# A change to a kernel

A Trainium2 kernel in Tile. Each change is traced through the code before it is run; then its result is given, and at the end why.

## The inputs

From the reference program:

~~~python
D_MODEL = 1024
BATCH = 1
SEQ = 1024
DEPTH = 1
HGRN_EXPAND = 128
HGRN_WIDTH = D_MODEL
HGRN_HEADS = HGRN_WIDTH // HGRN_EXPAND
HGRN_HEAD_V = HGRN_WIDTH // HGRN_HEADS
HGRN_CHUNK = 16
POOL_WINDOWS = (2, 4, 8, 16)
POOL_GROUPS = len(POOL_WINDOWS)
POOL_WIDTH = D_MODEL
POOL_GROUP_DIM = POOL_WIDTH // POOL_GROUPS
D_FF = 4 * D_MODEL
IN_COLS = 4 * HGRN_WIDTH + POOL_WIDTH + 2 * D_MODEL
DEEPNORM_ALPHA = (2.0 * DEPTH) ** 0.25
DEEPNORM_BETA = (8.0 * DEPTH) ** -0.25
LN_EPS = 1e-5
RMS_EPS = 1e-6
kernel_name = "hgrn2_multiscale_pool_gated_hybrid_deepnorm"
_drawn_inputs = setup_inputs
def setup_inputs(seed: int = 0) -> dict:
    key = jax.random.key(seed)
    ks = jax.random.split(key, 15)
    f32 = jnp.float32
    nrm = lambda k, s: jax.random.normal(k, s, f32)
    return {
        "x": nrm(ks[0], (BATCH, SEQ, D_MODEL)),
        "w_in": nrm(ks[1], (DEPTH, D_MODEL, IN_COLS)) * D_MODEL ** -0.5,
        "lb_logits": nrm(ks[2], (DEPTH + 1, HGRN_WIDTH)) * 0.5,
        "hgrn_norm_g": 1.0 + 0.05 * nrm(ks[3], (DEPTH, HGRN_WIDTH)),
        "w_a": nrm(ks[4], (DEPTH, HGRN_WIDTH, D_MODEL)) * HGRN_WIDTH ** -0.5,
        "w_pool": nrm(ks[5], (DEPTH, POOL_GROUPS, POOL_GROUP_DIM, POOL_GROUP_DIM)) * POOL_GROUP_DIM ** -0.5,
        "pool_scale": 1.0 + 0.05 * nrm(ks[6], (DEPTH, POOL_WIDTH)),
        "w_out": nrm(ks[7], (DEPTH, D_MODEL, D_MODEL)) * (D_MODEL ** -0.5) * DEEPNORM_BETA,
        "ln1_g": 1.0 + 0.05 * nrm(ks[8], (DEPTH, D_MODEL)),
        "ln1_b": 0.02 * nrm(ks[9], (DEPTH, D_MODEL)),
        "w_up": nrm(ks[10], (DEPTH, D_MODEL, D_FF)) * D_MODEL ** -0.5,
        "w_down": nrm(ks[11], (DEPTH, D_FF, D_MODEL)) * (D_FF ** -0.5) * DEEPNORM_BETA,
        "ln2_g": 1.0 + 0.05 * nrm(ks[12], (DEPTH, D_MODEL)),
        "ln2_b": 0.02 * nrm(ks[13], (DEPTH, D_MODEL)),
    }
def setup_inputs(seed=0):
    import zlib
    import numpy as np
    out = dict(_drawn_inputs(seed))
    spreads = {}
    factors = {'lb_logits': 6.24, 'hgrn_norm_g': 8.0, 'pool_scale': 4.593, 'ln1_b': 2.727, 'ln2_b': 2.755}
    for name, (base, spread) in spreads.items():
        noise = np.random.default_rng([zlib.crc32(name.encode()), seed]).standard_normal(out[name].shape)
        drawn = base * np.exp(spread * noise) if base else spread * noise
        out[name] = __import__('jax').numpy.asarray(drawn.astype(out[name].dtype))
    for name, factor in factors.items():
        out[name] = (out[name] * factor).astype(out[name].dtype)
    return out
~~~

## The kernel

This version passes the check below. Parts that the changes do not touch are left out, as marked.

~~~python
import math
from contextlib import ExitStack, contextmanager, nullcontext
import concourse.bass as bass
import concourse.tile as tile
from concourse import mybir
from concourse.masks import make_identity
from concourse._compat import with_exitstack
F32 = mybir.dt.float32
F32R = mybir.dt.float32r
U32 = mybir.dt.uint32
AF = mybir.ActivationFunctionType
ALU = mybir.AluOpType
_TC = dict(schedule_with_timeline_sim=True)
P = 128
S = 1024
D = 1024
FF = 4096
KT = D // P
HEADS = 8
HALF = 512
CH = HALF // P
# ... lines 22 to 39 left out
IDLE_PRODUCTS = (6, 3)
WINDOWS = (2, 4, 8, 16)
ALPHA = 2.0 ** 0.25
# ... lines 43 to 65 left out
):
    nc = tc.nc
    V, A, G, PE = nc.vector, nc.scalar, nc.gpsimd, nc.tensor
    x2, out2 = x[0], out[0]
    w_in, w_a, w_out, w_up, w_down, w_pool = (
        t[0] for t in (w_in, w_a, w_out, w_up, w_down, w_pool)
    )
    const = ctx.enter_context(tc.tile_pool(name="const", bufs=1))
    pp = ctx.enter_context(tc.tile_pool(name="pp", bufs=4, space=PSUM))
    hd = ctx.enter_context(tc.tile_pool(name="hd", bufs=1, space=bass.MemoryType.DRAM))
    stat = ctx.enter_context(tc.tile_pool(name="stat", bufs=1))
    pad = ctx.enter_context(tc.tile_pool(name="pad", bufs=1, side="right"))
    G.memset(pad.tile([P, 24], F32, name="pad_top"), 0.0)
# ... lines 79 to 81 left out
    def nm(s):
        seq[0] += 1
        return f"{s}_{seq[0]}"
    def act_tile():
        return act.tile([P, 2, HALF], F32R, tag="act", name=nm("act"))
    hg_tags = ["hg", "sc"]
    def ps_tile(tag="pj", bufs=4):
# ... lines 89 to 92 left out
    def f(t):
        return t.bitcast(F32)
# ... lines 95 to 100 left out
    def split_act(src):
        t = act_tile()
        hi, lo = t[:, 0], t[:, 1]
        A.copy(hi, src)
        V.tensor_sub(lo, src, f(hi))
        return hi, lo
    def split(src, tile_of):
        hi, lo = tile_of(), tile_of()
        A.copy(hi, src)
        V.tensor_sub(lo, src, f(hi))
        return hi, lo
    def split_into(t, src):
        hi = A.copy(t[:, 0], src)
        return V.tensor_sub(t[:, 1], src, f(t[:, 0])), hi
    ident = const.tile([P, P], F32, name="ident")
    make_identity(nc, ident)
    cmask = const.tile([P, 2, P], F32, name="cmask")
    G.memset(cmask, 1.0)
    G.affine_select(
# ... lines 120 to 122 left out
    for b in range(4):
        part = cmask[b * 32 : (b + 1) * 32, 1]
        G.affine_select(
# ... lines 126 to 128 left out
    eps_rms = const.tile([P, 1], F32, name="eps_rms")
    G.memset(eps_rms, RMS_EPS)
    eps_ln = const.tile([P, 1], F32, name="eps_ln")
    G.memset(eps_ln, LN_EPS)
    inv_n = const.tile([P, HALO], F32, name="inv_n")
    for i in range(HALO):
        G.memset(inv_n[:, i : i + 1], 1.0 / (i + 1))
    r = [None] * 8
    xp = {name: [None] * CH for name in ("a11", "a12", "a22", "s1", "s2", "s3", "s4")}
    made_last, made_hi, made_kp = {}, {}, {}
    @contextmanager
    def behind_parts(name):
        with tc.issue_after(made_last[name]), tc.issue_after(made_hi[name]):
            yield
    def transposed(tiles, off, kp, tag):
        ps = ps_tile(tag, 4 if tag == "pj" else 2)
        for c in range(CH):
            done = PE.transpose(ps[:, c * P : (c + 1) * P], tiles[c][:, off + kp * P : off + (kp + 1) * P], ident)
        return ps, done.ins
    def in_parts(name, kp, src):
        xp[name][kp] = act_tile()
        made_last[name], made_hi[name] = made_kp[name, kp] = [i.ins for i in split_into(xp[name][kp], src)]
    xt = [[None] * CH for _ in range(3)]
    def minus_sum(out, a, b):
        V.scalar_tensor_tensor(out, a, -1.0, b, ALU.mult, ALU.subtract)
    def first_tokens(name, *tags):
        for kp in range(CH):
# ... lines 156 to 168 stand in the diff
                V.tensor_add(a11[kp], s[kp], a11[kp])
            elif name == "s4":
                V.tensor_sub(a12[kp], a12[kp], s[kp])
            in_parts(name, kp, dict(s3=s, s2=s, s1=a11, s4=a12)[name][kp] if name != "a22" else ps)
            if name == "a22":
                V.tensor_sub(s[kp], ps, s[kp])
        return turned
    def prod(ps, w, name, first):
        wh, wl = w
        for k in range(CH):
            th, tl = xp[name][k][:, 0], xp[name][k][:, 1]
            with tc.high_priority(PRIO_WHOLE) if k else nullcontext():
                PE.matmul(ps, wh[:, k], th, start=first and k == 0, stop=False, skip_group_check=True)
            with tc.high_priority(PRIO_WHOLE):
                PE.matmul(ps, wh[:, k], tl, start=False, stop=False, skip_group_check=True)
                PE.matmul(ps, wl[:, k], th, start=False, stop=k == CH - 1, skip_group_check=True)
    def block_tile(shape=(CH, P)):
        return wq.tile([P, *shape], F32, tag="raw", name=nm("raw"), bufs=6)
    def wide_block(src, kh, c, t):
        rows_of = src[kh * HALF : (kh + 1) * HALF, :].rearrange("(k p) c -> p k c", p=P)
        done = nc.sync.dma_start(out=t, in_=rows_of[:, :, c : c + t.shape[2]])
        return t, done
    def wide_blocks(src, c1, tile_of):
        raw = [wide_block(src, kh, c1, tile_of().rearrange("p k n c -> p k (n c)"))[0] for kh in range(2)]
        return [raw[kh][:, :, n * P : (n + 1) * P] for kh in range(2) for n in range(2)]
    def loaded_blocks(src, c1, c2, done=None):
        raw = {}
        for i in ((0, 0), (1, 0), "t", (0, 1), (1, 1)):
            raw[i] = block_tile(), None
            if i != "t":
                raw[i] = wide_block(src, i[0], (c1, c2)[i[1]], raw[i][0])
        if done is not None:
            done.append(raw[1, 1][1])
        return [raw[i][0] for i in ((0, 0), (0, 1), (1, 0), (1, 1), "t")]
    def w_tile():
        return wq.tile([P, CH, P], F32R, tag="w", name=nm("w"), bufs=NW)
    hi_of, lo_of, last_act, last_add = [], [], [None], [None]
    def w_part(src):
        hi, lo = w_tile(), w_tile()
        hi_of.append(A.copy(hi, src).ins)
        lo_of.append(V.tensor_sub(lo, src, f(hi)).ins)
        return hi, lo
# ... lines 211 to 214 left out
    def noted(i):
        last_act[0] = i.ins
# ... lines 217 to 227 left out
    def c_tile(short=None):
        return spare.pop() if spare else c_wide(short)[:, HALO:]
# ... lines 230 to 233 left out
    def pair(raw, rooms, takes, pz_tag="pj", twin=False, pc_tag="pj", turned=False):
        b11, b12, b21, b22, t = raw if len(raw) == 5 else (*raw, None)
        c, ps = {}, {}
# ... lines 237 to 246 left out
        def t3():
# ... lines 248 to 250 left out
        def t2():
# ... lines 252 to 255 left out
        def make_t2():
            if turned:
                minus_sum(b12, c["t"], b11)
            else:
                V.tensor_add(b12, c["t"], b11)
        def t4():
# ... lines 262 to 268 left out
        def t1():
# ... lines 270 to 274 left out
        def p1(w):
# ... lines 276 to 278 left out
        def p2(w):
# ... lines 280 to 283 left out
        def p7(w):
# ... lines 285 to 290 left out
        def p6(w):
# ... lines 292 to 296 left out
        def p4(w):
# ... lines 298 to 301 left out
        def p5(w):
# ... lines 303 to 305 left out
        def p3(w):
# ... lines 307 to 309 left out
        def t0():
            return w_part(b11)
        def b_21():
            return w_part(b21)
        def b_22():
            return w_part(b22)
        middle = (
            ((t3, p7), (t4, p4), (t2, p6), (t1, p5)) if twin else ((t2, p6), (t3, p7), (t1, p5), (t4, p4))
        )
        return tuple(
            ((operand,), ((operand, product),)) for operand, product in ((t0, p1), (b_21, p2), *middle, (b_22, p3))
        )
    turning = [iter(())]
    def run(*pairs, made=(), behind=()):
        for i, steps in enumerate(zip(*pairs)):
# ... lines 325 to 327 left out
            with tc.issue_after(made_last[behind[i]]) if behind and behind[i] else nullcontext():
                ws = [{operand: operand() for operand in operands} for operands, _ in steps]
            for n in range(len(ws[0])):
                if made_now:
                    made_now.pop(0)()
                for w, (_, products) in zip(ws, steps):
# ... lines 334 to 340 left out
    def run_ahead(steps):
        for (operand,), ((_, product),) in steps:
            w = operand()
            finish_pending()
            def product_and_turn(product=product, w=w):
                product(w)
                next(turning[0], None)
            pending.append(product_and_turn)
    def run_second(pairs, third):
# ... lines 350 to 356 stand in the diff
            (later("s4", after="s1"),), (),
        )
        behind = (None, "s3", None, None, None)
        run(*(p[2 : 3] for p in pairs), made=made, behind=behind)
        run(third[:1])
        run(*(p[3 : 5] for p in pairs), made=made[1:], behind=behind[1:])
        run(third[1:2])
        run(*(p[5 :] for p in pairs), made=made[3:], behind=behind[3:])
    def row_tile():
        return w_tile().rearrange("p k c -> p (k c)")
    def dram(name, width=HALF):
        return hd.tile([P, width], F32, tag=name, name=name)
    vd = [[dram(f"v{u}_{nh}", CH * HALF) for nh in range(2)] for u in range(2)]
# ... lines 370 to 386 stand in the diff
        x_rows = [xr.tile([P, CH, D], F32, name=f"x{u}", bufs=1) for u in range(2)]
        for t in range(8):
            r[t] = x_rows[t // CH][:, t % CH]
        xt[:] = (
            [xr.tile([P, HALF], F32, name=f"xt{i}", bufs=1) for i in range(CH)],
            [r[c][:, :HALF] for c in range(CH)], [r[c][:, HALF:] for c in range(CH)],
        )
        def load_x(u, w):
            rows_of = x2[u * HALF : (u + 1) * HALF, w].rearrange("(t p) c -> p t c", p=P)
            return nc.sync.dma_start(out=x_rows[u][:, :, w], in_=rows_of)
        def act_rows():
            return [f(act_tile()) for _ in range(2)]
        def wide_rows():
            return [xr.tile([P, CH, HALF], F32, tag="b", name=nm("b"), bufs=1)]
        def raw_tile_rows():
            return [block_tile((1, HALF)) for _ in range(4)]
        def load_block(tiles, kh, nh, ks=None):
            n = CH // len(tiles)
            for i, t in enumerate(tiles):
                k0, k1 = ks or (i * n, i * n + n)
                rows_of = w_in[kh * HALF + k0 * P : kh * HALF + k1 * P, 2 * D + nh * HALF : 2 * D + (nh + 1) * HALF]
# ... lines 408 to 410 left out
        blocks = b11, b22, b21, b12 = wide_rows(), raw_tile_rows(), act_rows(), act_rows()
        for k0, k1 in ((0, 1), (1, 2), (2, 4)):
            load_x(0, slice(k0 * P, k1 * P))
            load_block(b11, 0, 0, (k0, k1))
        load_x(0, slice(HALF, D))
        load_block(b21, 1, 0)
        load_x(1, slice(0, HALF))
        load_block(b22, 1, 1)
        load_block(b12, 0, 1)
        last_x = load_x(1, slice(HALF, D))
        b11, b22, b21, b12 = (rows_of_block(t) for t in blocks)
        def parts(rows):
            return [split(row, row_tile) for row in rows]
        def three(ps, w, name, k, c, first):
            t = slice(c * P, (c + 1) * P)
            th, tl = xp[name][k][:, 0, t], xp[name][k][:, 1, t]
            PE.matmul(ps, th, w[k][0], start=first, stop=False, skip_group_check=True)
            PE.matmul(ps, th, w[k][1], start=False, stop=False, skip_group_check=True)
            PE.matmul(ps, tl, w[k][0], start=False, stop=k == CH - 1, skip_group_check=True)
# ... lines 430 to 439 left out
                ps = ps_tile("hg", 2)
# ... lines 441 to 453 left out
        def copied(rooms, room):
            def take(c, ps):
                rooms[c] = room()
                A.copy(rooms[c], ps)
# ... lines 458 to 461 left out
        def take_p4(c, ps):
            c21[c] = r[CH + c][:, HALF:]
            taken["a22", c] = V.tensor_add(c21[c], c22[c], ps).ins
        def take_p6(c, ps):
            made_last["p6"] = taken["s2", c] = V.tensor_add(c21[c], c21[c], ps).ins
# ... lines 467 to 475 left out
        def first_turned(kp, tag):
            banks[kp], done = transposed(r[:CH], 0, kp, tag)
            in_parts("a11", kp, banks[kp])
            return done
        def row_parts(kp, behind):
            lo_done, hi_done = made_kp["a11", behind]
            with tc.issue_after(lo_done), tc.issue_after(hi_done):
                w.extend(parts([b11[kp]]))
        def first_products(k, cs):
            th, tl = xp["a11"][k][:, 0], xp["a11"][k][:, 1]
            for t, wk in ((th, w[k][0]), (th, w[k][1]), (tl, w[k][0])):
                for c in cs:
                    done = PE.matmul(
# ... lines 489 to 491 left out
            return done.ins
        def bank_copied(kp):
            A.copy(xt[0][kp], banks[kp])
        idle_products(IDLE_PRODUCTS[0])
        w += parts(b11[:1])
        turned = first_turned(0, "tr")
        with tc.issue_after(turned):
            done = idle_products(IDLE_PRODUCTS[1])
        with tc.issue_after(done):
            done = first_products(0, (0, 1))
        with tc.issue_after(done):
# ... lines 503 to 510 stand in the diff
            first_turned(2, "hg")
            row_parts(2, 2)
            first_turned(3, "hg")
            bank_copied(0)
            row_parts(3, 3)
            first_products(1, (2, 3))
        for kp in range(1, CH):
            bank_copied(kp)
        with behind_parts("a11"):
            V.tensor_max(lb, prm[:, 0:8], prm[:, 8:16])
            V.tensor_sub(e01[:, 0:8], prm[:, 0:8], lb)
            V.tensor_sub(e01[:, 8:16], prm[:, 8:16], lb)
            A.activation(e01, e01, AF.Exp)
            V.tensor_add(lb, e01[:, 0:8], e01[:, 8:16])
            V.reciprocal(lb, lb)
            V.tensor_mul(lb, lb, e01[:, 0:8])
            V.tensor_scalar(one_lb, lb, -1.0, 1.0, ALU.mult, ALU.add)
            g_neg = e01[:, 0:8]
            V.tensor_scalar_mul(g_neg, g_col, -1.0)
        done = first_products(2, range(CH))
        with tc.issue_after(done):
            first_tokens("a12", "tr")
# ... lines 533 to 536 left out
        with behind_parts("a11"):
            w = parts(b21)
        second_tokens("s3", "tr")
        by_rows(w, "a12", take_p2)
        with behind_parts("a12"):
            for k in range(CH):
                V.tensor_sub(b22[k], b22[k], b12[k])
            w = parts(b22)
        second_tokens("a22", "tr")
        c22_rooms = iter(r[CH:])
        by_rows(w, "s3", copied(c22, lambda: next(c22_rooms)[:, :HALF]))
        with behind_parts("s3"):
            for k in range(CH):
                V.tensor_add(b22[k], b22[k], b11[k])
                V.tensor_sub(b21[k], b21[k], b22[k])
            w = parts(b21)
        second_tokens("s2")
        by_rows(w, "a22", take_p4)
        with behind_parts("a22"):
            w = parts(b22)
        with tc.issue_after(taken["a22", 1]):
            second_tokens("s1")
        onto_chain(w, "s2", False, take_p6)
        with tc.issue_after(taken["a22", 1]):
            for k in range(CH):
                V.tensor_sub(b12[k], b12[k], b11[k])
            w = parts(b12)
        with behind_parts("s2"):
            again = wide_rows()
            load_block(again, 1, 1)
            b22 = rows_of_block(again)
        with tc.issue_after(taken["s2", 1]):
            second_tokens("s4")
        onto_chain(w, "s1", False, take_p5)
        with behind_parts("s1"):
            w = parts(b22)
        onto_chain(w, "s4", False, take_p3)
    od = [[dram(f"o{h}_{u}") for u in range(2)] for h in range(HEADS)]
    ogd = [[dram(f"og{h}_{u}") for u in range(2)] for h in range(HEADS)]
    gad = [[dram(f"ga{j}_{u}") for u in range(2)] for j in range(8)]
    gbd = [[dram(f"gb{j}_{u}") for u in range(2)] for j in range(8)]
    pod = [[dram(f"po{j}_{u}") for u in range(2)] for j in range(8)]
# ... lines 579 to 584 stand in the diff
            nc.sync.dma_start(out=raw[k], in_=src[(k2 + k) * P : (k2 + k + 1) * P, cc * HALF : (cc + 1) * HALF])
        return raw
    def loaded(src, tile_of):
        t = tile_of()
        nc.sync.dma_start(out=t, in_=src)
        return t
    last_load = [None]
    def o_operand(name, queue=None):
        where = dict(a11=lambda kp: od[kp][0], a12=lambda kp: od[kp + CH][0], a22=lambda kp: od[kp + CH][1])
        for kp in range(CH):
            src = where[name](kp) if name in where else osd[name][kp]
            xp[name][kp] = act_tile()
            t = c_tile()
            load = (queue or nc.sync).dma_start(out=t, in_=src)
            if queue is None:
                last_load[0] = load.ins
            split_into(xp[name][kp], t)
    FIRST = {(0, 0): ("s3", "s2", "s4"), (0, 1): ("s1",), (1, 0): (), (1, 1): ()}
    ONTO = {(0, 0): (), (0, 1): ("s3", "s2", "s4"), (1, 0): ("s4",), (1, 1): ("s2", "s1", "s4")}
    def put_output(h, u, t):
        right, kp = divmod(h, CH)
        if (right, u) != (0, 1):
            nc.sync.dma_start(out=od[h][u], in_=t)
        for name in FIRST[right, u]:
            nc.sync.dma_start(out=osd[name][kp], in_=t)
        for name in ONTO[right, u]:
            nc.gpsimd.dma_start(out=osd[name][kp], in_=t, accum_op=ALU.add)
    hg_scope = ExitStack()
    hgp = hg_scope.enter_context(tc.tile_pool(name="hgp", bufs=1, reuse_waits="tile"))
    mg_scope = ExitStack()
    with tc.tile_pool(name="tmp", bufs=1, side="right", reuse_waits="tile") as tmp:
        starts = hgp.tile([P, NB // 2, SUB], F32, name="starts")
        G.memset(starts, 0.0)
        G.memset(starts[:, :, 0:1], 1.0)
        att = hgp.tile([P, CH, P], F32, name="att")
        G.memset(att, 0.0)
# ... lines 621 to 624 left out
        RINGS = dict(q=3, f=4, og=1, v=2, tA=2, tH=2, st=2)
        def tt(tag, dtype=F32):
            pool = tmp if tag in ("q", "f", "og", "v") else hgp
            return pool.tile([P, HALF], dtype, tag=tag, name=nm(tag), bufs=RINGS.get(tag, 1))
        def small(tag, shape, bufs=2):
            n = math.prod(shape[1:])
            t = hgp.tile([P, max(n, LINE)], F32, tag=tag, name=nm(tag), bufs=bufs)[:, :n]
# ... lines 632 to 659 left out
        def values(h, u):
            src = vd[u][h // CH].rearrange("p (c d) -> p c d", d=HALF)[:, :, h % CH * P : (h % CH + 1) * P]
            return loaded(src, lambda: tmp.tile([P, CH, P], F32, tag="v", name=nm("v"), bufs=RINGS["v"]))
# ... lines 663 to 688 left out
        held, pool_parts = [None, None], []
        def pool_products():
            def ring(*tags):
                tags = list(tags)
                def tile(dtype=F32):
                    tags.append(tags.pop(0))
                    return tt(tags[-1], dtype)
                return tile
            pod_tile, w_tiles = ring("tA", "tA", "st", "st", "tH", "tH"), ring("tD", "tE", "tF", "og")
# ... lines 698 to 704 left out
            def parts(g, u, raw, pods):
                with behind_weight():
# ... lines 707 to 709 left out
                    for t in pods:
                        hi, lo = row_tile(), row_tile()
# ... lines 712 to 730 left out
                    ps = ps_tile("tr", 2)
# ... lines 732 to 747 left out
        def pooled(g):
            j, win = 2 * g, WINDOWS[g]
            def mean(c, u):
# ... lines 751 to 810 left out
        class Half:
# ... lines 812 to 893 left out
                pt = ps_tile("tr", 2)
# ... lines 895 to 898 left out
            def scores(self):
# ... lines 900 to 903 left out
                for c in range(CH):
                    for b in range(4):
                        lo = c * P + b * 32
                        score(place(c, b), lo, self.kc[:, lo : lo + 32], self.qc[:, lo : lo + 32])
                for c in range(CH):
                    for b in (0, 2):
                        lo = c * P + b * 32
# ... lines 911 to 928 left out
                ds = ps_tile("hg", 2)
# ... lines 930 to 940 left out
            def outputs(self):
                self.og = loaded(ogd[self.h][self.u], lambda: tt("og"))
                o = ps_tile("hg", 2)
# ... lines 944 to 950 left out
                for c in range(CH):
                    A.activation(on[:, chunk(c)], o[:, chunk(c)], AF.Square, accum_out=ss[:, c : c + 1])
                A.activation(ss, ss, AF.Sqrt, bias=eps_rms, scale=1.0 / P)
                V.reciprocal(ss, ss)
                self.o, self.root = o, ss
            def scale_outputs(self):
                with behind_act():
                    for c in range(CH):
                        w = chunk(c)
                        A.activation(self.on[:, w], self.o[:, w], AF.Copy, scale=self.root[:, c : c + 1])
            def turn_outputs(self):
                pt = ps_tile("tr", 2)
                for c in range(CH):
                    PE.transpose(pt[:, chunk(c)], self.on[:, chunk(c)], ident)
                gain = (g_neg if self.u else g_col)[:, self.h : self.h + 1]
                V.scalar_tensor_tensor(self.og, pt, gain, self.og, ALU.mult, ALU.mult)
                put_output(self.h, self.u, self.og)
        def recurrence():
# ... lines 969 to 976 left out
            for n in range(2 * HEADS + 1):
# ... lines 978 to 993 left out
                            old.turn_outputs()
                        if now:
                            now.states()
                        if nxt:
                            nxt.load()
                    else:
                        next(pieces, None)
                    yield
# ... lines 1002 to 1012 stand in the diff
                else:
                    dict(gates=gates, pooled=pooled, output_gates=output_gates)[what](j)
            finish_pending()
            stream = pool_products()
            next(stream)
            for j, counts in POOL_AFTER.items():
                turning[0] = beside(stream, counts)
                gates(j)
# ... lines 1021 to 1024 left out
        hg_scope.close()
        hg_tags.append("sc")
        mg = mg_scope.enter_context(tc.tile_pool(name="mg", bufs=1, reuse_waits="tile"))
        def mg_tile(tag, bufs):
            return lambda: (pk[0] if tag == "ga" else mg).tile([P, HALF], F32, tag=tag, name=nm(tag), bufs=bufs)
        pk, free_halves = [], []
        def half_act():
            if not free_halves:
                t = f(act_tile())
                free_halves.extend((t[:, 0], t[:, 1]))
            return free_halves.pop(0)
        def gated(j, u, park):
            def take(src):
                with tc.issue_after(last_load[0]):
                    t = merged[u][j] = loaded(gad[j][u], mg_tile("ga", 8) if park else half_act)
                    more = loaded(pbd[j][u], mg_tile("gb", 2))
                V.tensor_mul(t, t, src)
                V.tensor_add(t, t, more)
            return take
        def mg_raw():
            return mg.tile([P, CH, 2, P], F32, tag="raw", name=nm("raw"), bufs=3)
        def a_pair(p):
            cols = 2 * p * P, (2 * p + 1) * P
            raw = loaded_blocks(w_a, *cols) if p in (0, 3) else wide_blocks(w_a, cols[0], mg_raw)
            if p == 1:
                raw[0], _ = wide_block(w_a, 0, cols[0], block_tile())
# ... lines 1051 to 1069 stand in the diff
            t = act_tile()
# ... lines 1071 to 1095 stand in the diff
            if i == 0:
                with behind_weight(-3):
                    o_operand(names[1], nc.gpsimd)
            elif names[i + 1]:
                o_operand(names[i + 1])
            run(*(p[i : i + 1] for p in two))
        with tc.issue_after(pool_parts[0]), tc.issue_after(pool_parts[1]):
            o_operand("a11", nc.gpsimd)
        for i in range(2):
            step(i)
    pk_scope = ExitStack()
    pk.append(pk_scope.enter_context(tc.tile_pool(name="pk", bufs=1, side="right", reuse_waits="tile")))
# ... lines 1108 to 1141 stand in the diff
            out.append(tile_of())
            nc.scalar.dma_start(out=out[-1], in_=src.to_broadcast([P, D]))
# ... lines 1144 to 1161 stand in the diff
                PE.matmul(ps, xh[:, w], wh, start=fresh and k == 0, stop=False, skip_group_check=True)
# ... lines 1163 to 1214 stand in the diff
    def down_rows(b, out):
        rows_of = w_down[b * M * 2 * P : (b + 1) * M * 2 * P, :].rearrange("(n s p) c -> s p n c", s=2, p=P)
        def load(s, n, behind):
            with tc.issue_after(behind.ins):
                nc.sync.dma_start(out=out[s][:, n : n + 2], in_=rows_of[s][:, n : n + 2])
        return [lambda behind, s=s, n=n: load(s, n, behind) for s in range(2) for n in range(0, M, 2)]
    with tc.tile_pool(name="up", bufs=1, side="right", reuse_waits="tile") as up:
        n_c[0] = 0
        def c_wide(short=None):
            n_c[0] += 1
            pool, n = ((ca, 4), (up, 4), (ca, 4), (up, 4), (wq, 2))[n_c[0] % 5]
            return pool.tile([P, HALF + 2 * HALO], F32, tag="c", name=nm("c"), bufs=n)[:, : HALO + HALF]
        def up_raw_tile():
            return up.tile([P, CH, 2, P], F32, tag="raw", name=nm("raw"), bufs=2)
        def relu2(t, src):
            A.activation(t, src, AF.Relu)
            A.activation(t, t, AF.Square)
            return t
        def units(i, raw):
# ... lines 1234 to 1236 left out
            def take(n):
                def take(src):
                    h[n] = relu2(c_tile() if n == 1 else src, src)
                return take
            def last(src):
                take(1)(src)
                h11, h12, h21, h22 = h
                s1 = c_tile()
# ... lines 1245 to 1250 left out
                s2 = c_tile()
                V.tensor_sub(s2, s1, h11)
                put(2, s2)
                s4 = c_tile()
                V.tensor_sub(s4, h12, s2)
                put(1, h12)
                put(6, s4)
            return pair(raw, (c_tile,) * 3, (take(0), last, take(2), take(3)), "hg", i < 2, "tr" if i == 2 else "pj")
        blocks = loaded_blocks(w_up, 0, P), wide_blocks(w_up, 2 * P, up_raw_tile)
# ... lines 1260 to 1266 stand in the diff
            nc.sync.dma_start(out=raw[2 * kh + n], in_=rows_of)
        third = units(2, raw)
        with tc.issue_after(turned[1]):
            run(pairs[1][:1])
        with tc.issue_after(turned[3]):
            run(pairs[1][1:2])
        run_second(pairs, third)
        spare[:] = [*xt[2], *(r[t][:, HALF:] for t in range(CH, 8))]
# ... lines 1275 to 1289 stand in the diff
        dh = [high_low(act_tile) for _ in range(4)]
        dw = [high_low(act_tile) for _ in range(4)]
        t1, t2 = f(act_tile()), [f(act_tile()) for _ in range(2)]
        touched, h_load = set(), []
        def turn(ring):
            ring.append(ring.pop(0))
            return ring[-1]
        def add_to(t, n, ps):
            y = r[t][:, n * HALF : (n + 1) * HALF]
            if (t, n) not in touched:
                V.scalar_tensor_tensor(y, y, ALPHA, ps, ALU.mult, ALU.add)
                touched.add((t, n))
# ... lines 1302 to 1305 left out
        def parts(hi, lo, src):
            A.copy(hi, src)
            V.tensor_sub(lo, src, f(hi))
            return hi, lo
        steps = (
            ("p1", 0, 1, True, (0, 0)), ("p7", 5, 0, True, (1, 1)), ("p6", 2, 1, False, (1, 0)),
            ("p4", 3, 0, False, (1, 0)), ("p5", 4, 1, False, (1, 1)), ("p3", 6, 1, False, (0, 1)),
            ("p2", 1, 0, True, (0, 0)),
        )
        NBLK = NP // M
        banks = [[ps_tile() for _ in range(CH)], [ps_tile(tag, 2) for tag in ("hg", "hg", "tr", "tr")]]
        ws = ws0
        def down_operands(b, name, slot):
            ops = []
            for g in range(2):
                h, (hh, hl), (wh, wl) = turn(hf), turn(dh), turn(dw)
                for p in range(2):
                    h_load[:] = [nc.sync.dma_start(out=h[:, p], in_=hid[b * M + g * 2 + p][slot])]
                b11, b12, b21, b22 = quarters(ws, g)
                if name == "p7":
                    V.tensor_sub(t2[g], b22, b12)
                elif name == "p6":
                    V.tensor_add(t2[g], t2[g], b11)
                elif name == "p4":
                    V.tensor_sub(t2[g], b21, t2[g])
                elif name == "p5":
                    V.tensor_sub(t1, b12, b11)
                src = dict(p1=b11, p2=b21, p7=t2[g], p6=t2[g], p4=t2[g], p5=t1, p3=b22)[name]
                ops.append((*parts(hh, hl, h), *parts(wh, wl, src)))
            return ops
        def down_tile(ops, chain, fresh, c):
            ps = banks[1 - chain][c]
            w = slice(c * P, (c + 1) * P)
# ... lines 1339 to 1350 left out
        name, slot, chain, fresh, (u, nh) = steps[0]
        ops = down_operands(0, name, slot)
        done = [(c, down_tile(ops, chain, fresh, c)) for c in range(CH)]
        ops = down_operands(0, *steps[1][:2])
        load_y(0)
        for c, ps in done:
            add_to(c, nh, ps)
    def last_norm(t):
        mv = stat.tile([P, 4], F32, tag="lmv", name=nm("lmv"), bufs=4)
        junk = dr.tile([P, D], F32, tag="junk", name=nm("junk"))
        A.activation(junk, r[t], AF.Copy, accum_out=mv[:, 3:4])
        A.activation(mv[:, 0:1], mv[:, 3:4], AF.Copy, scale=-1.0 / D)
        A.activation(junk, r[t], AF.Square, bias=mv[:, 0:1], accum_out=mv[:, 1:2])
# ... lines 1364 to 1368 left out
    def end_norm(t, mv, z, *parts):
        y, junk = r[t], dr.tile([P, D], F32, tag="junk", name=nm("junk"))
        V.tensor_scalar(mv[:, 2:3], mv[:, 0:1], mv[:, 1:2], -1.0 / D, ALU.add, ALU.mult)
        A.activation(junk, y, AF.Square, bias=mv[:, 2:3], accum_out=mv[:, 3:4])
# ... lines 1373 to 1379 left out
    dr = ctx.enter_context(tc.tile_pool(name="dr", bufs=1, side="right", reuse_waits="tile"))
    hf.append(dr.tile([P, 2, HALF], F32, tag="hf", name=nm("hf")))
# ... lines 1382 to 1388 left out
                t = fw.tile([P, M, 2, HALF], F32R, tag="draw", name=nm("dx"), bufs=2)
                ring[:0] = [(t[:, n], t[:, n + 1]) for n in (0, 2)]
        for i, (name, slot, chain, fresh, (u, nh)) in enumerate(steps):
# ... lines 1392 to 1394 left out
                ws_nxt = [(fw if b % 2 else dr).tile([P, M, D], F32, tag="draw", name=nm("draw"), bufs=2) for _ in range(2)]
# ... lines 1396 to 1399 left out
                g2, b2 = ln_params(lambda: dr.tile([P, D], F32, tag="ln", name=nm("ln"), bufs=2), ln2_g, ln2_b)
# ... lines 1401 to 1413 left out
    sums = [stat.tile([P, 4], F32, tag="lmv", name=nm("lmv"), bufs=4) for _ in range(CH)]
    for i, c in ((0, 0), (0, 1), (1, 0), (1, 1), (0, 2), (1, 2), (0, 3), (1, 3)):
        _, _, chain, fresh, (_, nh) = ends[i]
        ps = down_tile(ops[i], chain, fresh, c)
# ... lines 1418 to 1427 left out
def kernel(**inputs):
# ... lines 1429 to 1435 left out
    for name in _INS:
        a = _np.ascontiguousarray(inputs[name])
        arrays[f"in_{name}_dram"] = a
        args.append(nc.dram_tensor(f"in_{name}_dram", a.shape, _mybir.dt.from_np(a.dtype), kind="ExternalInput").ap())
    for i, (shape, dtype) in enumerate(_OUTS):
        dt = _mybir.dt.from_np(_np.dtype(dtype))
        args.append(nc.dram_tensor(f"out_{i}_dram", shape, dt, kind="ExternalOutput").ap())
# ... lines 1443 to 1447 left out
~~~

## The check

Each version is built for the chip and then run in the instruction-level simulator with its race detector on. The run must end, and the outputs must be finite and agree with the reference within bounds. A version can fail by a data race, a semaphore race, a deadlock, NaN or inf, wrong values, a read of memory that it has not written, or a refusal by the build. The simulator fills memory that was never written with NaN and refuses most reads of bytes that still belong to an earlier tile. Tile gives a tile its slot at its first write; tiles of one tag take their slots in the order in which the code first writes them, while other ready work may be reordered; a deadlock over slots is found when the kernel is built. The race detector takes semaphore waits and drains, with what follows from them, as order. Queue order serves between TensorE's matmuls and transposes, except in the row-tile case below; on another engine it does not order a compute instruction's write after an earlier compute instruction's read, whatever the distance. It also counts as data races, when nothing orders them, two engines on one PSUM bank and 32-partition quadrant, reads included; two matmuls from different row tiles of one tiling mode into one bank and quadrant; and two Pool instructions in which different Q7 cores both read or both write the same 16 partitions, the cores being counted from each operand's start partition. A wait on an engine's compute instruction covers its earlier compute instructions. Most reads of SBUF or PSUM bytes last written under another tensor's name are refused, padding included.

## Change 1, to the kernel above

~~~diff
--- before.py
+++ after.py
@@ -156,13 +156,28 @@
             ps, _ = transposed(r[:CH], HALF if name == "a12" else 0, kp, tags[kp % len(tags)])
             in_parts(name, kp, ps)
             A.copy(xt[name == "a12"][kp], ps)
-    def second_tokens(name, *tags):
+    def normed(out, ps, col):
+        return A.activation(out, ps, AF.Identity, bias=bias_of[col], scale=gain_of[col])
+    def first_normed(name, *tags):
+        right = name == "a12"
+        for kp in range(CH):
+            ps, _ = transposed(r[:CH], HALF * right, kp, tags[kp % len(tags)])
+            t, x = act_tile(), xt[right][kp]
+            xp[name][kp] = t
+            made_hi[name] = normed(t[:, 0], ps, CH * right + kp).ins
+            normed(x, ps, CH * right + kp)
+            made_last[name] = V.tensor_sub(t[:, 1], x, f(t[:, 0])).ins
+    def second_tokens(name, *tags, normal=False):
         a11, a12, s = xt
         turned = []
         for kp in range(CH):
             if name in ("s3", "a22"):
                 ps, done = transposed(r[CH:], HALF if name == "a22" else 0, kp, tags[kp % len(tags)])
                 turned.append(done)
+                if normal:
+                    t = s[kp] if name == "s3" else c_tile()
+                    normed(t, ps, kp + CH * (name == "a22"))
+                    ps = t
             if name == "s3":
                 V.tensor_sub(s[kp], a11[kp], ps)
             elif name == "s1":
@@ -350,7 +365,7 @@
         def later(name, tag=None, after=None):
             def made():
                 with tc.issue_after(made_last[after]) if after else nullcontext():
-                    second_tokens(name, tag)
+                    second_tokens(name, tag, normal=True)
             return made
         made = (
             (lambda: None, later("a22", "tr")), (later("s2", after="s3"),), (later("s1", after="s2"),),
@@ -370,17 +385,20 @@
     ca = ctx.enter_context(tc.tile_pool(name="ca", bufs=4, reuse_waits="tile"))
     wq = w_scope.enter_context(tc.tile_pool(name="wq", bufs=1, side="right", reuse_waits="tile"))
     with tc.tile_pool(name="xr", bufs=8, side="right", reuse_waits="tile") as xr:
-        prm_r = xr.tile([32, P], F32, tag="prm", name="prm_r", bufs=1)
+        prm_r = xr.tile([48, P], F32, tag="prm", name="prm_r", bufs=1)
         nc.scalar.dma_start(out=prm_r[0:16, :], in_=lb_logits.rearrange("l (j p) -> (l j) p", p=P))
         nc.scalar.dma_start(out=prm_r[16:24, :], in_=hgrn_norm_g[0].rearrange("(j p) -> j p", p=P))
         nc.scalar.dma_start(out=prm_r[24:32, :], in_=pool_scale[0].rearrange("(j p) -> j p", p=P))
-        prm = const.tile([P, 32], F32, name="prm")
+        nc.scalar.dma_start(out=prm_r[32:40, :], in_=ln1_g[0].rearrange("(j p) -> j p", p=P))
+        nc.scalar.dma_start(out=prm_r[40:48, :], in_=ln1_b[0].rearrange("(j p) -> j p", p=P))
+        prm = const.tile([P, 48], F32, name="prm")
         ps = ps_tile("hg", 2)
         def idle_products(n):
             for _ in range(n):
                 done = PE.matmul(ps[:, P : 2 * P], ident, ident, start=True, stop=True)
             return done.ins
         g_col, pscale = prm[:, 16:24], prm[:, 24:32]
+        gain_of, bias_of = ([prm[:, n + k : n + k + 1] for k in range(KT)] for n in (32, 40))
         lb = const.tile([P, 8], F32, name="lb")
         one_lb = const.tile([P, 8], F32, name="one_lb")
         e01 = const.tile([P, 16], F32, name="e01")
@@ -503,8 +521,8 @@
             first_turned(1, "tr")
             row_parts(1, 0)
             first_products(0, (2, 3))
-            done = PE.transpose(ps[:, 0:32], prm_r, ident[0:32, 0:32]).ins
-        V.tensor_copy(prm, ps[:, 0:32])
+            done = PE.transpose(ps[:, 0:48], prm_r, ident[0:48, 0:48]).ins
+        V.tensor_copy(prm, ps[:, 0:48])
         with tc.issue_after(done):
             done = first_products(1, (0, 1))
         with tc.issue_after(done):
@@ -579,6 +597,9 @@
     pbd = [[dram(f"pb{j}_{u}") for u in range(2)] for j in range(8)]
     osd = {name: [dram(f"{name}_{kp}") for kp in range(CH)] for name in ("s1", "s2", "s3", "s4")}
     merged = [[None] * KT for _ in range(2)]
+    out_td = {name: [dram(f"w{name}_{k}") for k in range(CH)] for name in ("t1", "t2", "t3", "t4")}
+    def out_rows_of(kh, nh):
+        return [w_out[k * P : (k + 1) * P, nh * HALF : (nh + 1) * HALF] for k in range(kh * CH, kh * CH + CH)]
     def raw_rows(src, k2, cc):
         raw = [block_tile((HALF,)) for _ in range(2)]
         for k in range(2):
@@ -1002,11 +1023,26 @@
                 for _ in pieces:
                     pass
                 now, old = nxt, now
+        def out_sums(k, *tags):
+            rooms = [tt(tag) for tag in tags]
+            for t, (kh, nh) in zip(rooms, ((0, 1), (1, 1), (0, 0), (1, 0))):
+                nc.sync.dma_start(out=t, in_=out_rows_of(kh, nh)[k])
+            b12, b22, b11, b21 = rooms
+            V.tensor_sub(b22, b22, b12)
+            V.tensor_sub(b12, b12, b11)
+            V.tensor_add(b11, b22, b11)
+            V.tensor_sub(b21, b21, b11)
+            for name, t in (("t3", b22), ("t1", b12), ("t2", b11), ("t4", b21)):
+                nc.gpsimd.dma_start(out=out_td[name][k], in_=t)
         inputs = [None] * HEADS
         head_inputs(0, (None, None, "p6", None, None, None, None))
+        out_sums(0, "tH", "tH", "st", "st")
+        out_sums(1, "tA", "tA", "tE", "tD")
         with tc.manual_schedule(engines={mybir.EngineType.PE}):
             turns = turning[0] = recurrence()
             output_gates(0)
+            for k in (2, 3):
+                out_sums(k, "tH", "tH", "st", "st")
             for what, j in ORDER:
                 if what == "inputs":
                     head_inputs(j)
@@ -1051,19 +1087,15 @@
             room = mg_tile("room", 6)
             takes = [gated(2 * p + i, u, p < 2) for u in range(2) for i in range(2)]
             return pair(raw, (room, room, room), takes, "hg", True, turned=True)
-        def out_rows(kh, nh, tile_of):
-            return [
-                loaded(w_out[k * P : (k + 1) * P, nh * HALF : (nh + 1) * HALF], tile_of)
-                for k in range(kh * CH, kh * CH + CH)
-            ]
         def split_tokens(srcs):
             return [split_act(t) for t in srcs]
         def split_rows(srcs, tile_of):
             made = []
-            for t in srcs:
-                hi, lo = tile_of()
+            for src in srcs:
+                t, (hi, lo) = c_tile(), tile_of()
+                nc.gpsimd.dma_start(out=t, in_=src)
                 A.copy(hi, t)
-                G.tensor_sub(lo, t, f(hi))
+                V.tensor_sub(lo, t, f(hi))
                 made.append((hi, lo))
             return made
         def act_parts():
@@ -1071,25 +1103,16 @@
             return t[:, 0], t[:, 1]
         def tokens(u, kh):
             return merged[u][kh * CH : kh * CH + CH]
-        out_ops, b_rows = {}, {}
+        out_ops = {}
         def split_a11():
             out_ops["p1"] = [split_tokens(tokens(0, 0))]
+        def make_s3():
             for k in range(CH):
-                G.tensor_sub(merged[1][k], merged[0][k], merged[1][k])
+                V.tensor_sub(merged[1][k], merged[0][k], merged[1][k])
         def split_b11():
-            b_rows["b11"] = out_rows(0, 0, c_tile)
-            out_ops["p1"].append(split_rows(b_rows["b11"], act_parts))
-        def make_t3_t1():
-            b12, b22 = b_rows["t1"], b_rows["t3"] = [out_rows(kh, 1, half_act) for kh in range(2)]
-            for k in range(CH):
-                G.tensor_sub(b22[k], b22[k], b12[k])
-                G.tensor_sub(b12[k], b12[k], b_rows["b11"][k])
-        def make_t2():
-            b_rows["t2"] = b_rows["b11"]
-            for t, t3 in zip(b_rows["t2"], b_rows["t3"]):
-                G.tensor_add(t, t3, t)
-        def split_t2():
-            out_ops["p6"] = [split_rows(b_rows["t2"], act_parts)]
+            out_ops["p1"].append(split_rows(out_rows_of(0, 0), act_parts))
+        def split_b21():
+            out_ops["p2"] = [split_rows(out_rows_of(1, 0), act_parts)]
         names = ("a11", "a12", "s3", "a22", "s2", "s1", "s4", None)
         two = [a_pair(p) for p in range(2)]
         def step(i):
@@ -1108,34 +1131,12 @@
     for i in range(2, 7):
         step(i)
     two = [a_pair(p) for p in range(2, 4)]
-    then = split_a11, lambda: None, split_b11, make_t3_t1, make_t2, split_t2, lambda: None
+    then = split_a11, make_s3, split_b11, split_b21, lambda: None, lambda: None, lambda: None
     for i, after in enumerate(then):
         run(*(p[i : i + 1] for p in two))
         after()
     mg_scope.close()
     rows = rows_scope.enter_context(tc.tile_pool(name="rows", bufs=8, reuse_waits="tile"))
-    def stats(t, cc, st):
-        V.bn_stats(st[:, cc], t[:, cc * HALF : (cc + 1) * HALF])
-    def layer_norm(t, st, gamma, beta, fast=0):
-        mv = stat.tile([P, 4], F32, tag="lmv", name=nm("lmv"), bufs=4)
-        mean, rstd = mv[:, 0:1], mv[:, 2:3]
-        V.bn_aggr(mv[:, 0:2], st)
-        A.activation(rstd, mv[:, 1:2], AF.Sqrt, bias=eps_ln)
-        if fast:
-            parts = [slice(i, i + D // fast) for i in range(0, D, D // fast)]
-            for w in parts:
-                V.scalar_tensor_tensor(t[:, w], t[:, w], mean, gamma[:, w], ALU.subtract, ALU.mult)
-            V.reciprocal(rstd, rstd)
-            for w in parts:
-                V.scalar_tensor_tensor(t[:, w], t[:, w], rstd, beta[:, w], ALU.mult, ALU.add)
-            return
-        V.reciprocal(rstd, rstd)
-        V.tensor_scalar(mv[:, 3:4], mean, rstd, -1.0, ALU.mult, ALU.mult)
-        A.activation(t, t, AF.Identity, bias=mv[:, 3:4], scale=rstd)
-        V.tensor_mul(t, t, gamma)
-        G.tensor_add(t, t, beta)
-    def stat_tile():
-        return stat.tile([P, 2, 6], F32, tag="lst", name=nm("lst"), bufs=8)
     def ln_params(tile_of, *srcs):
         out = []
         for src in srcs:
@@ -1144,18 +1145,17 @@
         return out
     NP = FF // P // 2
     hid = [[hd.tile([P, HALF], F32, tag=f"h{i}_{s}", name=f"h{i}_{s}") for s in range(7)] for i in range(NP)]
-    xd = [hd.tile([P, D], F32, tag=f"x{t}", name=f"x{t}") for t in range(8)]
-    st1 = [None] * 8
-    g1, b1 = ln_params(lambda: f(act_tile()).rearrange("p a b -> p (a b)"), ln1_g, ln1_b)
+    nd, xd = ([hd.tile([P, D], F32, tag=f"{n}{t}", name=f"{n}{t}") for t in range(8)] for n in ("n", "x"))
+    junk = f(act_tile()).rearrange("p a b -> p (a b)")
     chains = [[ps_tile(tag, 2) for tag in ("hg", "hg", "tr", "tr")], [ps_tile() for _ in range(CH)]]
-    begun = set()
+    begun, sums = set(), [None] * 8
     def out_product(name, chain, fresh, u, nh, whole, then=None):
         xs, ws = out_ops[name]
         for c in range(CH):
             t = u * CH + c
             if r[t] is None:
                 r[t] = rows.tile([P, D], F32, tag="rows", name=nm("r"))
-                st1[t] = stat_tile()
+                sums[t] = stat.tile([P, 4], F32, tag="sums", name=nm("sums"), bufs=8)
                 nc.sync.dma_start(out=r[t], in_=x2[t * P : (t + 1) * P, :])
             ps, w = chains[chain][c], slice(c * P, (c + 1) * P)
             for k, ((xh, xl), (wh, wl)) in enumerate(zip(xs, ws)):
@@ -1163,52 +1163,51 @@
                 PE.matmul(ps, xh[:, w], wl, start=False, stop=False, skip_group_check=True)
                 PE.matmul(ps, xl[:, w], wh, start=False, stop=k == CH - 1, skip_group_check=True)
             y = r[t][:, nh * HALF : (nh + 1) * HALF]
+            scale = 1.0 if (t, nh) in begun else ALPHA
+            begun.add((t, nh))
             with tc.high_priority(PRIO):
-                if (t, nh) in begun:
-                    V.tensor_add(y, y, ps)
+                if whole:
+                    V.scalar_tensor_tensor(y, y, scale, ps, ALU.mult, ALU.add, accum_out=sums[t][:, nh : nh + 1])
                 else:
-                    V.scalar_tensor_tensor(y, y, ALPHA, ps, ALU.mult, ALU.add)
-                    begun.add((t, nh))
-                if whole:
-                    stats(r[t], nh, st1[t])
+                    V.scalar_tensor_tensor(y, y, scale, ps, ALU.mult, ALU.add)
             if then:
                 then(t)
     def norm_row(t):
-        layer_norm(r[t], st1[t], g1, b1, 2 if t >= 6 else 0)
+        y, mv = r[t], sums[t]
+        V.tensor_scalar(mv[:, 2:3], mv[:, 0:1], mv[:, 1:2], -1.0 / D, ALU.add, ALU.mult)
+        A.activation(junk, y, AF.Square, bias=mv[:, 2:3], accum_out=mv[:, 3:4])
+        A.activation(mv[:, 3:4], mv[:, 3:4], AF.Sqrt, bias=eps_ln, scale=1.0 / D)
+        V.reciprocal(mv[:, 3:4], mv[:, 3:4])
+        V.tensor_mul(mv[:, 2:3], mv[:, 2:3], mv[:, 3:4])
         for i in range(2 if t == 7 else 1):
             w = slice(i * HALF, (i + 1) * HALF) if t == 7 else slice(0, D)
-            nc.sync.dma_start(out=xd[t][:, w], in_=r[t][:, w])
-    def raw_row():
-        return block_tile((HALF,))
+            A.activation(y[:, w], y[:, w], AF.Identity, bias=mv[:, 2:3], scale=mv[:, 3:4])
+            nc.sync.dma_start(out=nd[t][:, w], in_=y[:, w])
     def row_parts():
         return row_tile(), row_tile()
+    r = [None] * 8
     s2 = [half_act() for _ in range(CH)]
     for k in range(CH):
         V.tensor_sub(s2[k], merged[1][CH + k], merged[1][k])
-    out_ops["p6"].insert(0, split_tokens(s2))
-    r = [None] * 8
     out_product("p1", 1, True, 0, 0, False)
+    out_ops["p2"].insert(0, split_tokens(tokens(0, 1)))
+    out_ops["p6"] = split_tokens(s2), split_rows(out_td["t2"], row_parts)
+    out_product("p2", 0, True, 0, 0, True)
     for k in range(CH):
         V.tensor_add(merged[0][k], s2[k], merged[0][k])
-    out_ops["p5"] = split_tokens(tokens(0, 0)), split_rows(b_rows["t1"], row_parts)
+    out_ops["p5"] = split_tokens(tokens(0, 0)), split_rows(out_td["t1"], act_parts)
     out_product("p6", 1, False, 1, 0, False)
-    b21 = out_rows(1, 0, raw_row)
-    out_ops["p2"] = split_tokens(tokens(0, 1)), split_rows(b21, act_parts)
-    t4 = [half_act() for _ in range(CH)]
-    for t, row, t2 in zip(t4, b21, b_rows["t2"]):
-        G.tensor_sub(t, row, t2)
-    out_product("p5", 1, False, 1, 1, False)
     for k in range(CH):
         V.tensor_sub(merged[0][CH + k], merged[0][CH + k], s2[k])
-    out_ops["p3"] = split_tokens(tokens(0, 1)), split_rows(out_rows(1, 1, c_tile), row_parts)
-    out_product("p2", 0, True, 0, 0, True)
-    out_ops["p7"] = split_tokens(tokens(1, 0)), split_rows(b_rows["t3"], act_parts)
+    out_ops["p3"] = split_tokens(tokens(0, 1)), split_rows(out_rows_of(1, 1), row_parts)
+    out_product("p5", 1, False, 1, 1, False)
+    out_ops["p7"] = split_tokens(tokens(1, 0)), split_rows(out_td["t3"], act_parts)
     out_product("p3", 1, False, 0, 1, True, norm_row)
-    out_ops["p4"] = split_tokens(tokens(1, 1)), split_rows(t4, act_parts)
+    out_ops["p4"] = split_tokens(tokens(1, 1)), split_rows(out_td["t4"], act_parts)
     out_product("p7", 0, True, 1, 1, True)
     xt[:] = [r[c][:, HALF:] for c in range(CH)], [c_tile() for _ in range(CH)], [r[c][:, :HALF] for c in range(CH)]
-    first_tokens("a12", "pj")
-    first_tokens("a11", "pj")
+    first_normed("a12", "pj")
+    first_normed("a11", "pj")
     out_product("p4", 0, False, 1, 0, True, norm_row)
     pk_scope.close()
     M = 4
@@ -1260,7 +1259,7 @@
         pairs = [units(i, raw) for i, raw in enumerate(blocks)]
         run(pairs[0][1:2])
         run(pairs[0][:1])
-        turned = second_tokens("s3", "tr", "hg")
+        turned = second_tokens("s3", "tr", "hg", normal=True)
         raw = [r[CH + n][:, :HALF].rearrange("p (k c) -> p k c", c=P) for n in range(4)]
         for kh, n in ((0, 0), (1, 0), (1, 1), (0, 1)):
             rows_of = w_up[kh * HALF : (kh + 1) * HALF, (4 + n) * P : (5 + n) * P].rearrange("(k p) c -> p k c", p=P)
@@ -1275,15 +1274,30 @@
         run(third[2:])
         spare.clear()
         rows_scope.close()
-        fw = ctx.enter_context(tc.tile_pool(name="fw", bufs=1, reuse_waits="tile"))
-        ws0 = [fw.tile([P, M, D], F32, tag="draw", name=nm("draw"), bufs=2) for _ in range(2)]
+        res_scope = ExitStack()
+        res = res_scope.enter_context(tc.tile_pool(name="res", bufs=1, reuse_waits="tile"))
+        g1, b1 = ln_params(lambda: res.tile([P, D], F32, tag="ln", name=nm("ln"), bufs=2), ln1_g, ln1_b)
+        def residual_row(t):
+            y = res.tile([P, D], F32, tag="y", name=nm("y"), bufs=3)
+            nc.gpsimd.dma_start(out=y, in_=nd[t])
+            for i in range(2):
+                w = slice(i * HALF, (i + 1) * HALF)
+                V.tensor_mul(y[:, w], y[:, w], g1[:, w])
+                V.tensor_add(y[:, w], y[:, w], b1[:, w])
+            nc.gpsimd.dma_start(out=xd[t], in_=y)
         for i in range(3, NP):
             done = []
             raw = loaded_blocks(w_up, i * 2 * P, i * 2 * P + P, done)
+            if i == NP - 3:
+                res_scope.close()
+                fw = ctx.enter_context(tc.tile_pool(name="fw", bufs=1, reuse_waits="tile"))
+                ws0 = [fw.tile([P, M, D], F32, tag="draw", name=nm("draw"), bufs=2) for _ in range(2)]
             if i == NP - 2:
                 for part in down_rows(0, ws0):
                     part(done[0])
             run(units(i, raw))
+            if i - 3 < 8:
+                residual_row(i - 3)
         def high_low(tile_of):
             return tile_of(), tile_of()
         hf = [f(act_tile()) for _ in range(2)]
~~~

### Trace

1. Hunks in order.
 - `normed`, `first_normed`, and `normal` in `second_tokens`: ACT applies gain and bias while evacuating transposes. They touch act tiles, `xt`, and four `c_tile()` for a22.
 - `later`: passes `normal=True`.
 - `prm_r`/`prm`: 32 to 48 rows/columns, plus two DMAs and `gain_of`, `bias_of`.
 - The transpose into `ps[:, 0:48]`.
 - `out_td`, `out_rows_of`: 16 DRAM tiles.
 - `out_sums`: tags tH, st, tA, tE, tD.
 - `split_rows` loads into `c_tile` on the gpsimd queue and subtracts on VectorE; `then` is reordered.
 - Old layer norm removed; `nd`, `junk`, `sums` added; `out_product` accumulates row sums; product order becomes p1 p2 p6 p5 p3 p7 p4.
 - First tokens become `first_normed`.
 - `res` pool, `residual_row`, and `fw` opened later.

2. Parameters. Rows 32:40 hold `ln1_g`, rows 40:48 hold `ln1_b`; all 48 rows are written (0:16, 16:24, 24:32, 32:40, 40:48). The transpose has K=48, identity `[0:48,0:48]` and output `[128,48]`; `V.tensor_copy(prm, ps[:, 0:48])` reads exactly those columns. `idle_products` writes columns 128:256 of the bank, so nothing overlaps. With n=32, `gain_of[k]` is column 32+k, and with n=40 `bias_of[k]` is 40+k. Column k comes from `(j p) -> j p`, that is, feature k*128+p. No printed line rewrites columns 32:48. The parameter bytes are sound.

3. Are feature indices right in the tokens? `first_normed("a12")`, kp=0 transposes columns 512:640 and uses col 4; kp=3 uses col 7. For a11, cols 0..3. In `second_tokens`, s3 uses `kp`, a22 uses `kp + CH`. These agree with the offsets `0` and `HALF` given to `transposed`.

4. Is `xt` overwritten too early? `xt[0]` is `r[c][:, HALF:]`, `xt[1]` four c tiles, `xt[2]` `r[c][:, :HALF]`. a12 comes first: it reads the right halves of rows 0..3 and writes c tiles. Then a11 reads the left halves and writes the right halves, whose transposes stand earlier in the code, and Tile records the write after read, the `nd` store's read included. s3 writes `s[kp]`, a left half, after a11's transposes. With `t = s[kp]`, `V.tensor_sub(s[kp], a11[kp], ps)` has `ps` equal to its output at the same elements; an exact in-place operand, not a shifted overlap. Values: s3 = a11 − a21, as wanted. For a22, `in_parts(name, kp, ps)` and `V.tensor_sub(s[kp], ps, s[kp])` both read the SBUF tile just written.

5. PSUM tags for `first_normed`: "pj" has 4 banks, held by `chains[1]`, whose last product is p3. p3 precedes `first_normed`; p7 and p4 use `chains[0]` (hg, tr). So the pj slots come free without waiting on p4. Both reads of a bank are ACT's, so no second reader meets it.

6. `out_sums`, k=0: rooms get (0,1)=b12, (1,1)=b22, (0,0)=b11, (1,0)=b21, matching the unpacking. Results: b22−b12 = t3; b12−b11 = t1, before b11 changes; t3+b11 = t2; b21−t2 = t4. The stores carry the same names. The removed code gave t3 = b22−b12, t1 = b12−b11, t2 = t3+b11, t4 = b21−t2: equal. All 16 tiles are written for k=0..3 before `split_rows(out_td[...])`.

7. Can `out_sums(2)` and `(3)` block on slots? Each takes both tH and both st slots; the stores release them, k=2 before k=3. Calls 0 and 1 precede the recurrence. Calls 2 and 3 follow `output_gates(0)`, which may have advanced the recurrence. If a `Half` then held a tH or st tile whose reader needed another tile of those tags, the order of first writes would form a cycle. The `Half` lines are left out; a cycle is not shown, so it remains a risk only. No PE instruction is added inside `manual_schedule`.

8. `split_rows`: a c tile is written by DMA, read by `A.copy` and `V.tensor_sub`, then free. hi and lo are written before the products. Calls before `xt`'s four c tiles were 4+4; now seven groups of four, 20 more. The ring in use there is left out. Each tile is short-lived: its only readers are `A.copy` and `V.tensor_sub`, which run once hi and lo have their slots.

9. Winograd order. p1 starts chain 1; p6, p5, p3 stay on it in the old order, so the carried sums are unchanged. p2 starts chain 0 and is evacuated; p7 starts it afresh, and p4 adds. Operands: p2 splits `tokens(0,1)` before `merged[0][CH+k]` loses s2; p5 splits `tokens(0,0)` after `+ s2`; p3 after `− s2`; `merged[1][k]` became s3 in `make_s3`, after all of `two` for j=0..3 had finished. Sound.

10. `begun`: (0..3, 0) ALPHA at p1, 1.0 at p2 with accum into column 0. (4..7, 0) ALPHA at p6, 1.0 at p4. (4..7, 1) ALPHA at p5, 1.0 at p7. (0..3, 1) ALPHA at p3, with accum into column 1. `norm_row(0..3)` runs in p3 with both columns written; `norm_row(4..7)` in p4 after p7. No unwritten sum is read.

11. `norm_row`: column 2 = (s0+s1)·(−1/D); Square with that bias sums the variance·D; Sqrt with scale 1/D and `eps_ln`; reciprocal; column 2 times rstd; Identity gives (y−mean)·rstd. Right. The Trainium skill's Vector page says a same-engine statistic used next can be stale without a semaphore; Tile emits those waits. `junk` is one act tile, first written at `norm_row(0)`, against two for the old g1 and b1.

12. act count: old t1, t3 and t4 halves (6 act tiles) are gone; b21 parts take the place of the early t2 parts; t2 and t1 exchange w and act rings. Pressure falls. With p4 and the eight `first_normed` tiles, about 17 are live, below the 28 that seven `xp` names of four take.

13. a22's four c tiles in the `up` ring (4 ca, 4 up, 2 wq, by index mod 5) shift later indices by four. Each is released by its own `in_parts` and the subtraction into `s[kp]`. Occupancy by a12 and the rooms of `pair` rests on omitted lines; no cycle follows from printed ones.

14. Residual. `res` needs 2+3 tiles of 4 KiB, 20 KiB, where `rows` took 32 KiB and `fw` takes 32. `residual_row` runs for i=3, a middle i=6, and i=10 (rows 0, 3, 7); `res_scope.close()` is at i=13, `fw` opens there, and `ws0` is first written at i=14. All `nd` bytes are written (row 7 in two halves). n·g1+b1 reaches `xd` before `load_y(0)`. The new stat tiles are smaller than the removed lst ones; `prm` grows 64 bytes.

15. Weighing: values, order and first writes close on printed lines. The riskiest new access is `out_sums(2)` taking all tH and st slots beside the recurrence; its own stores `nc.gpsimd.dma_start(out=out_td[name][k], in_=t)` release them, with the a22 c tiles next. Neither shows a cycle. The forecast is that the version will pass, with a slot deadlock as the main alternative.

Verdict before the run: it passes the check (chance of passing: 75 in 100).

### Result

The version deadlocked.

~~~text
DeadlockException: Deadlock detected!
Tile c_1726_9131 (needed by I-9132, InstActivation from kernel.py::160) is waiting for a slot of tag 'c' of pool 'wq' (bufs=2); all of that tag's slots are held by c_1668_8813, c_1671_8816.
Tile c_1735_9175 (needed by I-9176, InstTensorCopy from kernel.py::254) is waiting for a slot of tag 'c' of pool 'ca' (bufs=4); all of that tag's slots are held by c_1669_8814, c_1670_8815, c_1713_9085, c_1729_9142.
Tile w_1769_9359 (needed by I-9361, InstTensorCopy from kernel.py::223) is waiting for a slot of tag 'w' of pool 'wq' (bufs=10); all of that tag's slots are held by w_1746_9228, w_1747_9229, w_1748_9234, w_1749_9235, w_1754_9278, w_1755_9279, w_1756_9282, w_1757_9283, w_1767_9354, w_1768_9355.
Tile raw_1801_9584 (needed by I-9585, InstDMACopy from kernel.py::204) is waiting for a slot of tag 'raw' of pool 'wq' (bufs=6); all of that tag's slots are held by raw_1692_8982, raw_1719_9109, raw_1783_9459, raw_1797_9577, raw_1798_9579, raw_1800_9582.
If the tiles on a line above must be live at the same time, raise bufs= for their tag or give some of them another tag.
  line 1457, in kernel: with _tile.TileContext(nc, **_TC) as tc:
~~~

## Trying a fix

`c_1726`, first written by `normed` (line 160), is a `c_tile()` of a22. Both `wq` slots are held by `c_1668` and `c_1671`. The consecutive names 1668 to 1671 fit the four `c_tile()` of `xt[1]`, with 1669 and 1670 in `ca`. They hold a12 until `s4` updates it, after a22. The waits for `c_1735`, `w_1769` and `raw_1801` likely follow. Slots three names apart suggest an omitted ring of three; `split_rows` now takes 28 c tiles where 8 were taken, and 20 modulo 3 is 2, so `xt[1]` likely moved from three `ca` and one `wq` to two and two. A repair can free a22 from the c ring and leave one `wq` slot for the rooms of `pair`. Normalizing a22 in its PSUM bank does the first; fixed pools for `xt[1]` do the second.

~~~diff
--- before.py
+++ after.py
@@ -176,5 +176,5 @@
                 turned.append(done)
                 if normal:
-                    t = s[kp] if name == "s3" else c_tile()
+                    t = s[kp] if name == "s3" else ps
                     normed(t, ps, kp + CH * (name == "a22"))
                     ps = t
@@ -1206,5 +1206,9 @@
     out_ops["p4"] = split_tokens(tokens(1, 1)), split_rows(out_td["t4"], act_parts)
     out_product("p7", 0, True, 1, 1, True)
-    xt[:] = [r[c][:, HALF:] for c in range(CH)], [c_tile() for _ in range(CH)], [r[c][:, :HALF] for c in range(CH)]
+    a12_tiles = [
+        pool.tile([P, HALF + 2 * HALO], F32, tag="c", name=nm("c"), bufs=n)[:, HALO : HALO + HALF]
+        for pool, n in ((ca, 4), (ca, 4), (wq, 2), (ca, 4))
+    ]
+    xt[:] = [r[c][:, HALF:] for c in range(CH)], a12_tiles, [r[c][:, :HALF] for c in range(CH)]
     first_normed("a12", "pj")
     first_normed("a11", "pj")
~~~

a22 takes no c tile, so `normed` cannot wait for one, and the index in `up` advances as before the change. `xt[1]` leaves one `wq` and one `ca` slot. ScalarE writes fp32 over the same PSUM elements it reads. The main risk is that the old share of slots was inferred from left-out lines; a second slot cycle around `res` or the w ring could also have been hidden. Passing remains likelier than not. Chance of passing: 75 in 100.

The patched version passed the check.

The run confirms that with both hunks no slot cycle remains; the patched version was not run on a chip. The patch cures the fault: a22 needs no c tile. Neither hunk ran alone. "leave one `wq` slot for the rooms of `pair`" is not shown as a need: the message's c waiter on `wq` is a22's. The ring of three is a guess at left-out lines. Each a22 bank stays held through one more ScalarE pass.

## Why change 1 failed

By the check's stated slot rule, a first write takes a slot and tiles of one tag are first written in code order. A tile must therefore not need a slot whose holders are released only by work that needs that tile: the holders here stay live until `s4`, whose inputs come through a22. Before the change a22 was read straight from its PSUM bank and took no tile of tag "c".

On a chip. The build stops while the instructions are being ordered, so no program exists and nothing reaches a chip.

The trace in hindsight. Step 13 went wrong. It named the right place, "a22's four c tiles in the `up` ring", then closed it with "Each is released by its own `in_parts` and the subtraction into `s[kp]`" and "no cycle follows from printed ones". Release of the new tiles was checked; whether they could get a slot was not. Printed lines show the danger: `wq` has two "c" slots, the rotation fixes which pool each `c_wide` call gets, and the four a12 tiles stay live through `V.tensor_sub(a12[kp], a12[kp], s[kp])` of `s4`. That two of the four sit in `wq` is read from the message, where the holders `c_1668` to `c_1671` have the consecutive names that the list of four `c_tile()` in `xt[:]` gives. Step 8 rightly counted 20 more c tiles before that list, but did not ask to which pools they move its four tiles.

Step 15 ranked the `out_sums(2)` use of tH and st as the riskiest access; the message names neither tag, and the patched version keeps that code. Its "Neither shows a cycle" is false of the a22 c tiles, which it put next.

To carry over. When a change draws extra tiles of a tag, list the tiles that may already hold its slots in each pool, and check that a slot comes free for each new first write without any work that depends on that write. Waiting for a long-lived tile's last reader is fine when that reader does not depend on the new tile. That the new tile is itself released is not enough.
